# A change to a kernel

A Trainium2 kernel in raw Bass. Each change is traced through the code before it is run; then its result is given, and at the end why.

## The inputs

From the reference program:

~~~python
D_MODEL = 1024
BATCH = 1
SEQ = 256
DEPTH = 2
N_MIXERS = 2
HEAD_DIM = 64
N_HEADS = D_MODEL // HEAD_DIM
N_RWKV = (DEPTH + 1) // 2
N_MOBA = DEPTH // 2
DECAY_LORA = max(32, int(round(1.8 * D_MODEL ** 0.5 / 32)) * 32)
AAA_LORA = max(32, int(round(1.8 * D_MODEL ** 0.5 / 32)) * 32)
GATE_LORA = max(32, int(round(0.6 * D_MODEL ** 0.8 / 32)) * 32)
GN_EPS = HEAD_DIM * 1e-5
MOBA_BLOCK = 256
MOBA_TOPK = 3
Q_CHUNK = 128
ROPE_THETA = 10000.0
D_FF = -(-8 * D_MODEL // (3 * 256)) * 256
ALPHA = (2 * DEPTH) ** 0.25
BETA = (8 * DEPTH) ** -0.25
LN_EPS = 1e-5
DEPTH_2 = 4
N_MIXERS_2 = 3
N_A_LAYERS = (DEPTH_2 + 2) // 3
N_B_LAYERS = (DEPTH_2 + 1) // 3
N_C_LAYERS = DEPTH_2 // 3
RMS_EPS = 1e-6
CONV_W = 3
NA_HEAD_DIM = 64
NA_HEADS = D_MODEL // NA_HEAD_DIM
GRID_W = 64
NA_MAX_ROWS = 8
NA_COLS = 16
NA_QCOLS = 16
NA_SPAN = NA_QCOLS + NA_COLS
HYENA_ORDER = 2
HYENA_BANDS = 16
HYENA_EMB = 1 + 2 * HYENA_BANDS
HYENA_FILTER_HIDDEN = 64
HYENA_DECAY_TARGET = 1e-2
def setup_inputs(seed=0):
    out = dict(first_inputs(seed))
    for name, value in second_inputs(seed + 1).items():
        if name != "x":
            out[name + "_2"] = value
    return out
def setup_inputs(seed=0):
    import zlib
    import numpy as np
    out = dict(_drawn_inputs(seed))
    spreads = {}
    factors = {'rwkv_w1': 3.936,
     'rwkv_w2': 3.85,
     'rwkv_a0': 2.766,
     'rwkv_k_k': 3.86,
     'rwkv_gn_b': 5.739,
     'b_q_norm_g_2': 8.0,
     'b_k_norm_g_2': 8.0,
     'b_rpb_2': 36.557,
     'c_short_b_2': 6.875,
     'c_f_b1_2': 8.0,
     'c_f_b2_2': 8.0,
     'c_f_freq_2': 8.0}
    for name, (base, spread) in spreads.items():
        noise = np.random.default_rng([zlib.crc32(name.encode()), seed]).standard_normal(out[name].shape)
        drawn = base * np.exp(spread * noise) if base else spread * noise
        out[name] = __import__('jax').numpy.asarray(drawn.astype(out[name].dtype))
    for name, factor in factors.items():
        out[name] = (out[name] * factor).astype(out[name].dtype)
    return out
~~~

## The kernel

This version passes the check below. Parts that the changes do not touch are left out, as marked.

~~~python
from contextlib import ExitStack, contextmanager
import numpy as np
import concourse.bass as bass
from concourse import mybir
F32 = mybir.dt.float32
F32R = mybir.dt.float32r
BF16 = mybir.dt.bfloat16
U32 = mybir.dt.uint32
ALU = mybir.AluOpType
ACT = mybir.ActivationFunctionType
AX_X = mybir.AxisListType.X
P = 128
SEQ, D = 256, 1024
TT, KT = SEQ // P, D // P
# ... lines 15 to 30 left out
TWO_PI = 2.0 * np.pi
TWO_PI_HI = float(np.float32(TWO_PI))
# ... lines 33 to 38 stand in the diff
LAYER_NORMS = 4
class Tally:
# ... lines 41 to 51 left out
        before = dict(self.count)
# ... lines 53 to 60 left out
def program(nc, A, out, layers=LAYERS):
    ctx = ExitStack()
    quarters = sum(FFN_Q if kind == "ffn" else IN_Q + OUT_Q for kind in layers)
    def keep(name, shape, dtype=F32):
        return ctx.enter_context(nc.sbuf_tensor(name, shape, dtype))
    def sem(name):
        return ctx.enter_context(nc.semaphore(name))
    def scope(*tensors):
        with ExitStack() as s:
            return [s.enter_context(nc.sbuf_tensor(n, shape, (dtype or [F32])[0])) for n, shape, *dtype in tensors]
# ... lines 71 to 76 left out
    tok = keep("token_scratch", [P, TT, D])
    ident = keep("ident_sb", [P, P])
    identb = keep("identb_sb", [P, GROUP * P], BF16)
    taps = keep("taps_sb", [P, 2, 3, KT])
# ... lines 81 to 86 left out
    acc = ctx.enter_context(nc.psum_tensor("acc", [P, 4, 512], F32))
    aux = ctx.enter_context(nc.psum_tensor("aux", [P, 4, 512], F32))
    with ExitStack() as s:
        def rwkv(name, shape, dtype=F32):
            return s.enter_context(nc.sbuf_tensor(name, shape, dtype))
# ... lines 92 to 117 left out
    HH, HL, SILU, HM, FIRSTG = scope(
        ("hidden_hi", [P, FK, SEQ], F32R), ("hidden_lo", [P, FK, SEQ], F32R),
        ("silu_ff", [P, 2, TT, 256]), ("hidden_ff", [P, 2, TT, 256]), ("first_rms_gain", [P, D]))
    QTOK, KTOK, VTOK, QT, KTT2, SC, PR, PT, SUMS, NMAX, RSUM, ROPE, ROT, CAUSAL, QG, BIAS, BMASK, FLIP = scope(
        ("q_at", [P, TT, D]), ("k_at", [P, TT, D]), ("v_at", [P, TT, D]), ("q_turned", [P, KT, SEQ]),
# ... lines 123 to 125 left out
        ("causal_sb", [P, P], BF16), ("qk_gain", [P, 3, HD]), ("bias_at", [P, TT, HEADS, SEQ]),
        ("bias_mask", [P, TT, SEQ]), ("flip_sb", [P, P]))
# ... lines 128 to 146 stand in the diff
        "exp_ready", "scaled_ready",
        "group_turned", "group_copied", "pair_ready", "pair_masked", "pair2_ready", "level_ready", "level_masked", "level2_ready",
        "level_copied", "rhs_ready", "rhs_copied", "u_ready", "u_copied", "state_ready", "state_copied", "y_ready", "y_copied",
        "gate_ready",
        "silu_ready", "hidden_ready", "hidden_turned", "hidden_hi", "hidden_lo", "hidden_last",
# ... lines 152 to 158 stand in the diff
    W = (whi, wlo)
    def nth(q, at=None):
# ... lines 161 to 164 left out
    for n, kind in enumerate(layers):
# ... lines 166 to 169 left out
    def _(sp):
        sp.dma_start(XT, A["xT"]).then_inc(m["x_in"], 16)
        sp.dma_start(MU[:], A["mu"]).then_inc(m["x_in"], 16)
        for q in range(SLOTS):
            sp.dma_start(raw[:, q, :], A["weights"][q]).then_inc(w_full[q], 16)
            if q == 1:
                sp.dma_start(L1[:], A["lora1"]).then_inc(m["rwkv_in"], 16)
# ... lines 177 to 182 left out
        for q in range((rest + 1) * SLOTS, quarters):
            sp.wait_ge(w_lo[q % SLOTS], nth(q) - 1)
            sp.dma_start(raw[:, q % SLOTS, :], A["weights"][q]).then_inc(w_full[q % SLOTS], 16)
# ... lines 186 to 190 left out
    def _(pe):
        due = Tally(pe)
# ... lines 193 to 201 left out
        def block_tokens(q, pair, at=None):
# ... lines 203 to 207 left out
        def first_block(q, src, turn_after):
            turn(src, 0)
            for t in range(TT):
                for i in range(4):
                    if i % 2 == 0:
                        pe.wait_ge(m["operand_ready"], due(m["operand_ready"]))
                    if t == 0:
                        pe.wait_ge(w_lo[(q + i) % SLOTS], nth(q + i))
                    mm = part_tokens(q, i, 0, t)
                    if t == TT - 1:
# ... lines 218 to 224 stand in the diff
                    pe.wait_ge(m["operand_ready"], due(m["operand_ready"], 3 if i == 0 else 1))
                pe.wait_ge(w_lo[s], nth(q + i))
                for kk in range(2):
                    kt = 2 * i + kk
                    for c in range(4):
                        for x, w in PE_PASSES:
                            mm = pe.matmul(acc[:, 2 * pair + c // 2, (c % 2) * SEQ:(c % 2 + 1) * SEQ],
                                           W[w][:, s, kk * 512 + c * P:kk * 512 + (c + 1) * P], (ah, al)[x][:, kt, :],
# ... lines 233 to 238 stand in the diff
            steps += [(kt, t) for t in range(TT) for kt in range(tiles - 4, tiles)]
            seen = set()
# ... lines 241 to 256 left out
        def operand_steps():
            wait = lambda n: lambda: pe.wait_ge(m["operand_ready"], due(m["operand_ready"], n))
            return {(0, 0): wait(1), (0, 1): wait(2), (4, 1): wait(1)}
        def turn_tile(dst, src, flipped=False):
            return pe.matmul(dst, src, FLIP[:], start=True, stop=True) if flipped else pe.transpose(dst, src, ident[:])
        def turn(src, t, ready=1, flipped=False):
            if ready:
                pe.wait_ge(m["token_ready"], due(m["token_ready"], ready))
            for kt in range(KT):
                mm = turn_tile(aux[:, 2 * t + kt // 4, (kt % 4) * P:(kt % 4 + 1) * P], src[:, t, kt * P:(kt + 1) * P], flipped)
                if kt % 4 == 3:
                    mm.then_inc(m["turned"], 1)
        def rwkv(q):
# ... lines 270 to 274 left out
            def pair(q, first):
# ... lines 276 to 281 left out
            pe.wait_ge(m["rwkv_in"], due(m["rwkv_in"], 16))
# ... lines 283 to 293 left out
            pe.wait_ge(m["vec_in"], due(m["vec_in"], 16 * 9))
            pe.wait_ge(m["consts_in"], due(m["consts_in"], 16 * 2))
# ... lines 296 to 406 left out
            for t in range(TT):
                for c in range(2):
                    cs = slice(c * 512, (c + 1) * 512)
# ... lines 410 to 431 left out
        def attention(q, near):
# ... lines 433 to 439 left out
            for j in range(6):
# ... lines 441 to 446 left out
                if j == 4:
                    pe.wait_ge(m["qk_done"], due(m["qk_done"], 2))
                    if near:
                        pe.wait_ge(m["near_in"], due(m["near_in"], 16 * 3))
# ... lines 451 to 503 left out
        def conv(q):
            for t in range(TT):
                turn(tok, t)
            for j in range(6):
                if j >= 2:
                    freed = m["c_done"] if j < 4 else m["z_done"]
                    pe.wait_ge(freed, due(freed))
                block_channels(q + 4 * j, j % 2, operand_waits=(j == 0))
# ... lines 512 to 584 stand in the diff
                        for f in range(4):
# ... lines 586 to 591 stand in the diff
        for n, kind in enumerate(layers):
            {"rwkv": rwkv, "ffn": lambda q: ffn(q, n > LAYER_NORMS), "moba": lambda q: attention(q, False), "near": lambda q: attention(q, True),
             "conv": conv, "hyena": hyena}[kind](start[n])
    @block.scalar
    def _(act):
        due = Tally(act)
        def split(q, at=None):
# ... lines 599 to 602 left out
            act.activation(whi[:, s, :], raw[:, s, :], ACT.Copy).then_inc(w_hi[s], 1)
        def ahead(q, n, at=None):
            for k in range(n):
                if q + k + SLOTS < quarters:
                    split(q + k + SLOTS, at)
# ... lines 608 to 615 left out
        def residual(n, q):
            more = n < len(layers) - 1
            rms = more and n >= LAYER_NORMS - 1
            def square(t):
# ... lines 620 to 623 left out
                act.activation(tok[:, t, :], X[:, t, :], ACT.Square, accum_out=stat[:, 56 + t:57 + t]).then_inc(m["square_ready"], 1)
# ... lines 625 to 637 left out
        def rwkv(q):
# ... lines 639 to 650 left out
            act.activation(ah[:], MIX[0], ACT.Copy).then_inc(m["hi_ready"], 1)
# ... lines 652 to 656 left out
            act.activation(ah[:], MIX[1], ACT.Copy).then_inc(m["hi_ready"], 1)
            act.wait_ge(m["lora1_ready"], due(m["lora1_ready"]))
            act.activation(LA[0:LORA, :], aux[0:LORA, 1, 0:SEQ], ACT.Copy).then_inc(m["lora_mid"], 1)
# ... lines 660 to 664 left out
            act.activation(ah[:], MIX[1], ACT.Copy).then_inc(m["hi_ready"], 1)
# ... lines 666 to 672 left out
            for t in range(TT):
                act.wait_ge(m["cum_ready"], due(m["cum_ready"]))
                act.wait_ge(m["scaled_ready"], due(m["scaled_ready"]))
                for dst, b, sign in ((TMP[:, 0, :], 0, 1.0), (TMP[:, 1, :], 0, -1.0), (tok[:, 0, :], 2, 1.0)):
                    act.activation(dst.rearrange("p (c n) -> p c n", c=2), acc[:, b:b + 2, :], ACT.Exp, scale=sign).then_inc(m["exp_ready"], 1)
# ... lines 678 to 680 left out
            for g in range(HEADS // GROUP):
# ... lines 682 to 693 left out
                for c in range(TT):
                    act.wait_ge(m["rhs_ready"], due(m["rhs_ready"]))
                    act.activation(RHS[:], bank(c, 0)[:, 0:GROUP * HD], ACT.Copy).then_inc(m["rhs_copied"], 1)
                    act.wait_ge(m["u_ready"], due(m["u_ready"]))
                    act.activation(U[:, c, :], bank(c, 1)[:, 0:GROUP * HD], ACT.Copy).then_inc(m["u_copied"], 1)
# ... lines 699 to 703 left out
        def ffn(q):
# ... lines 705 to 709 left out
            def hidden_hi(dst, odd):
                act.wait_ge(m["hidden_turned"], due(m["hidden_turned"]))
                act.activation(dst, aux[:, odd, :].rearrange("p (k n) -> p k n", k=2), ACT.Copy).then_inc(m["hidden_hi"], 1)
# ... lines 713 to 721 left out
        def attention(q, near):
            for j in range(6):
                ahead(q + 4 * j, 4)
                if near and j < 4:
                    act.wait_ge(w_used[(q + 4 * j + 3) % SLOTS], nth(q + 4 * j + 3))
                    dst = (QTOK, KTOK)[j // 2]
# ... lines 728 to 730 left out
                    act.activation(ROT[:], acc[:, 2 * (j % 2):2 * (j % 2) + 2, :], ACT.Square).then_inc(m["qk_square"], 1)
                if j == 4:
                    for b in range(4):
                        act.wait_ge(m["qk_turned"], due(m["qk_turned"]))
                        act.activation(QT[:, 2 * b:2 * b + 2, :], aux[:, b, :], ACT.Copy).then_inc(m["qk_copied"], 1)
            for b in range(4):
                act.wait_ge(m["qk_turned"], due(m["qk_turned"]))
                act.activation(KTT2[:, 2 * b:2 * b + 2, :], aux[:, b, :], ACT.Copy).then_inc(m["qk_copied"], 1)
            def copy_probs(p):
                act.wait_ge(m["probs_turned"], due(m["probs_turned"]))
                if near:
                    act.activation(PT[:, p % 2, 0], aux[:, 0, :], ACT.Copy).then_inc(m["probs_copied_a"], 1)
                else:
                    act.activation(PT[:, p % 2, 0, 0, :], aux[:, 0, 0:SEQ], ACT.Copy)
                    act.activation(PT[:, p % 2, 0, 1, P:SEQ], aux[:, 0, SEQ + P:2 * SEQ], ACT.Copy).then_inc(m["probs_copied_a"], 1)
# ... lines 746 to 760 left out
        def conv(q):
            for j in range(6):
                ahead(q + 4 * j, 4)
                if j < 2:
                    act.wait_ge(w_used[(q + 4 * j + 3) % SLOTS], nth(q + 4 * j + 3))
                    act.activation(CT[:, 4 * j:4 * j + 4, :].rearrange("p (b k) n -> p b (k n)", b=2), acc[:, 2 * j:2 * j + 2, :], ACT.Copy)\
                       .then_inc(m["c_done"], 1)
                if j >= 4:
                    act.wait_ge(m["y_done"], due(m["y_done"]))
# ... lines 770 to 792 stand in the diff
            {"rwkv": rwkv, "ffn": ffn, "moba": lambda q: attention(q, False), "near": lambda q: attention(q, True),
# ... lines 794 to 796 left out
    def _(dve):
        due = Tally(dve)
        def split(q, at=None):
            s = q % SLOTS
            dve.wait_ge(w_hi[s], nth(q, at))
            dve.tensor_tensor(wlo[:, s, :], raw[:, s, :], whi[:, s, :].bitcast(F32), ALU.subtract).then_inc(w_lo[s], 1)
        def ahead(q, n, at=None):
            for k in range(n):
                if q + k + SLOTS < quarters:
                    split(q + k + SLOTS, at)
        def used(q, at=None):
            dve.wait_ge(w_used[q % SLOTS], nth(q, at))
        def step(instruction):
            instruction.then_inc(m["dve_step"], 1)
            dve.wait_ge(m["dve_step"], due(m["dve_step"]))
        def operand(t):
            for h in range(2):
                dve.wait_ge(m["hi_ready"], due(m["hi_ready"]))
                own = (slice(None), slice(4 * h, 4 * h + 4), slice(t * P, (t + 1) * P))
                dve.tensor_tensor(al[own], aux[:, 2 * t + h, :].rearrange("p (k n) -> p k n", n=P), ah[own].bitcast(F32), ALU.subtract)\
                   .then_inc(m["operand_ready"], 1)
# ... lines 818 to 820 left out
        def wide(v, shape, axis):
            return v.unsqueeze(axis).to_broadcast(shape)
        def by_head(x):
            return x.rearrange("p t (h d) -> p (t h) d", d=HD)
        def residual(n, q):
# ... lines 826 to 829 left out
            def add(t):
# ... lines 831 to 840 left out
            def norm(t):
                if layer_norm:
                    dve.wait_ge(m["residual_done"], TT * n + t + 1)
                    for c in range(2):
                        last = dve.bn_stats(stat[:, 32 + 6 * c:38 + 6 * c], X[:, t, c * 512:(c + 1) * 512])
                    step(last)
                    dve.bn_aggr(mom[:, t, :], stat[:, 32:44]).then_inc(m["ms_ready"], 1)
                    dve.wait_ge(m["rstd_ready"], due(m["rstd_ready"]))
                    step(dve.tensor_scalar(X[:, t, :], X[:, t, :], mom[:, t, 0:1], rstd[:, t:t + 1], ALU.subtract, ALU.mult))
                    step(dve.tensor_tensor(X[:, t, :], X[:, t, :], lng[:], ALU.mult))
                    dve.tensor_tensor(X[:, t, :], X[:, t, :], lnb[:], ALU.add)\
                       .then_inc(m["ln_done"] if rms else m["token_ready"] if more else m["y_final"], 1)
                if rms:
                    dve.wait_ge(m["rstd_ready"], due(m["rstd_ready"]))
                    dve.scalar_tensor_tensor(out=tok[:, t, :], in0=X[:, t, :], scalar=rstd[:, t:t + 1], in1=gain[:], op0=ALU.mult, op1=ALU.mult)\
                       .then_inc(m["token_ready"], 1)
            if n == 0:
                dve.wait_ge(m["res_in"], due(m["res_in"], 16))
            if layer_norm:
                dve.wait_ge(m["ln_in"], due(m["ln_in"], 32))
# ... lines 861 to 882 left out
        def rwkv(q):
# ... lines 884 to 942 left out
            for g in range(HEADS // GROUP):
# ... lines 944 to 949 left out
                for c in range(TT):
# ... lines 951 to 954 left out
                    for k in range(2):
                        two = bank(c, 1 + k).rearrange("p (h x n) -> p h x n", h=2, x=2)
# ... lines 957 to 961 left out
                for c in range(TT):
                    dve.wait_ge(m["pair2_ready"], due(m["pair2_ready"]))
                    for k in range(2):
                        two = bank(c, (3, 0)[k]).rearrange("p (h x n) -> p h x n", h=2, x=2)
# ... lines 966 to 998 left out
                dve.tensor_tensor(cols, cols, acc[:, 2 * t:2 * t + 2, :], ALU.mult).then_inc(m["token_ready"], 1)
# ... lines 1000 to 1019 left out
        def attention(q, near):
# ... lines 1021 to 1025 left out
            for j in range(6):
                ahead(q + 4 * j, 4)
                used(q + 4 * j + 3)
                dst, cs, banks = (QTOK, KTOK, VTOK)[j // 2], slice((j % 2) * 512, (j % 2 + 1) * 512), acc[:, 2 * (j % 2):2 * (j % 2) + 2, :]
# ... lines 1030 to 1081 left out
            def outputs(p):
                dve.wait_ge(m["o_ready"], due(m["o_ready"]))
                two = slice(2 * p, 2 * p + 2)
                step(dve.reciprocal(RSUM[:, :, two], SUMS[:, :, two]))
                for t in range(TT):
# ... lines 1087 to 1089 left out
                    if p == PAIRS - 1:
                        last.then_inc(m["token_ready"], 1)
# ... lines 1092 to 1102 left out
        def conv(q, layer):
            tap = lambda n, k: taps[:, layer, n, k:k + 1]
            for j in range(6):
# ... lines 1106 to 1108 left out
                part = lambda x: x[:, ks[0]:ks[-1] + 1, :]
                pairs = lambda x: part(x).rearrange("p (b k) n -> p b (k n)", b=2)
                if j >= 2:
                    used(q + 4 * j + 3)
                if j in (2, 3):
                    dve.wait_ge(m["c_done"], due(m["c_done"]))
                    dve.tensor_tensor(pairs(ZT), pairs(CT), banks, ALU.mult).then_inc(m["z_done"], 1)
# ... lines 1116 to 1123 left out
                    for k in ks:
                        last = dve.scalar_tensor_tensor(out=CV[:, k, 0:SEQ - 1], in0=ZT[:, k, 1:SEQ], scalar=tap(2, k), in1=CV[:, k, 0:SEQ - 1],
                                                        op0=ALU.mult, op1=ALU.add)
                    step(last)
                if j >= 4:
                    dve.tensor_tensor(pairs(YT), pairs(CV), banks, ALU.mult).then_inc(m["y_done"], 1)
                    dve.wait_ge(m["conv_hi_done"], due(m["conv_hi_done"]))
# ... lines 1131 to 1157 stand in the diff
                step(dve.tensor_scalar(ARG[:, 1, :], ARG[:, 1, :], -MAGIC, None, ALU.add))
# ... lines 1159 to 1167 stand in the diff
                src = lambda c: acc[:, 2 * (j % 2) + c // 2, (c % 2) * SEQ:(c % 2 + 1) * SEQ]
                tap = lambda n, c: TAPS3[:, n, 4 * j + c:4 * j + c + 1]
                for c in range(4):
                    last = dve.tensor_scalar(HCV[:, j % 2, c, :], src(c), tap(1, c), tap(3, c), ALU.mult, ALU.add)
                step(last)
                for c in range(4):
                    last = dve.scalar_tensor_tensor(out=HCV[:, j % 2, c, 1:SEQ], in0=src(c)[:, 0:SEQ - 1], scalar=tap(0, c),
                                                    in1=HCV[:, j % 2, c, 1:SEQ], op0=ALU.mult, op1=ALU.add)
                step(last)
                for c in range(4):
# ... lines 1178 to 1215 stand in the diff
        for n, kind in enumerate(layers):
            if kind == "conv":
# ... lines 1218 to 1224 left out
    def _(pool):
        due = Tally(pool)
        def load(dst, src, done):
            pool.dma_start(dst, src).then_inc(done, 16)
        def rsqrt(n):
            pool.wait_ge(m["ms_ready"], due(m["ms_ready"]))
            pool.tensor_tensor(rstd[:, 0:n], stat[:, 0:n], half[:, 0:n], ALU.pow).then_inc(m["rstd_ready"], 1)
        def power(t, mean_square, scale, eps):
            pool.tensor_scalar(stat[:, t:t + 1], mean_square, scale, eps, ALU.mult, ALU.add).then_inc(m["eps_added"], 1)
            pool.wait_ge(m["eps_added"], due(m["eps_added"]))
            pool.tensor_tensor(rstd[:, t:t + 1], stat[:, t:t + 1], half[:, 0:1], ALU.pow).then_inc(m["rstd_ready"], 1)
# ... lines 1236 to 1241 left out
        for dst, name in ((VEC, "vec"), ):
            load(dst[:], A[name].partition_broadcast(P), m["vec_in"])
        for dst, name in ((L2, "lora2"), (CUM, "cum"), (SPAN, "span"), (LMASK, "level_masks"), (STRICT, "strict"), (PICK, "pick"),
                          (G2, "g2a"), (G2b, "g2b")):
            load(dst[:], A[name], m["vec_in"])
        for dst, name in ((ident, "ident"), (taps, "taps")):
# ... lines 1248 to 1250 left out
        pool.wait_ge(m["consts_in"], due(m["consts_in"], 16 * 2))
        for h in range(GROUP):
            pool.tensor_copy(identb[:, h * P:(h + 1) * P], ident[:]).then_inc(m["identb_set"], 1)
        pool.wait_ge(m["halves_set"], due(m["halves_set"], 3))
        for _ in range(2):
# ... lines 1256 to 1268 left out
        def load_moba():
            load(ROPE[:], A["rope"], m["moba_in"])
            load(FLIP[:], A["causal"], m["causal_in"])
            pool.wait_ge(m["causal_in"], due(m["causal_in"], 16))
            pool.tensor_copy(CAUSAL[:], FLIP[:]).then_inc(m["causal_set"], 1)
        def load_near():
# ... lines 1275 to 1279 left out
            for r in range(ROWS):
                for s in range(ROWS):
# ... lines 1282 to 1284 left out
                    load(BIAS[of, r // 2, :, s * GRID_W:(s + 1) * GRID_W], src, m["bias_in"])
            pool.wait_ge(m["bias_in"], due(m["bias_in"], 16 * (1 + ROWS * ROWS)))
            for t in range(TT):
# ... lines 1288 to 1293 stand in the diff
            load(SKIP[:], A["f_skip"][0].partition_broadcast(P), m["hyena_in"])
            load(FW[0:EMB, 0, :], A["f_w1"], m["hyena_in"])
            load(FW[:, 1, :], A["f_w2"], m["hyena_in"])
            load(FW3[:], A["f_w3"][0], m["hyena_in"])
        def near():
# ... lines 1299 to 1308 stand in the diff
                if n < LAYER_NORMS:
                    pool.wait_ge(m["ms_ready"], due(m["ms_ready"]))
                    power(t, mom[:, t, 1:2], 1.0, LN_EPS)
                if rms:
                    pool.wait_ge(m["square_ready"], due(m["square_ready"]))
                    power(t, stat[:, 56 + t:57 + t], 1.0 / D, RMS_EPS)
            operands = sum(8 if kind in ("rwkv", "moba", "near", "hyena") else 4 for kind in layers[:n + 1])
            if n + 1 < len(layers):
                pool.wait_ge(m["operand_ready"], operands)
# ... lines 1318 to 1334 left out
def constants():
# ... lines 1336 to 1339 left out
    middle = i < P // 2
# ... lines 1341 to 1368 left out
    re, im, nyquist = np.cos(w), -np.sin(w), np.cos(np.pi * np.arange(SEQ))
    put = lambda a: np.concatenate([nyquist[:, None], a[:, 1:P]], 1)
    dft = np.stack([re[:, :P], re[:, P:], put(im), im[:, P:], im[:, :P], put(re)], 1)
# ... lines 1372 to 1426 left out
def kernel(**inputs):
# ... lines 1428 to 1431 left out
    A = {k: nc.dram_tensor(f"in_{k}", v.shape, mybir.dt.from_np(v.dtype), kind="ExternalInput").ap() for k, v in arrays.items()}
# ... lines 1433 to 1436 left out
~~~

## The check

Each version is built for the chip and then run in the instruction-level simulator with its race detector on. The run must end, and the outputs must be finite and agree with the reference within bounds. A version can fail by a data race, a semaphore race, a deadlock, NaN or inf, wrong values, a read of memory that it has not written, or a refusal by the build. The simulator fills memory that was never written with NaN and refuses most reads of bytes that still belong to an earlier tile.

## Change 1, to the kernel above

~~~diff
--- before.py
+++ after.py
@@ -33,6 +33,7 @@
 TWO_PI_LO = float(TWO_PI - TWO_PI_HI)
 PI_BELOW = 3.1415925
 ORDER, BANDS, FHID = 2, 16, 64
+SPECTRA = ((0, 0), (0, 1), (0, 5), (1, 4), (1, 3))
 EMB = 1 + 2 * BANDS
 IN_Q, OUT_Q, FFN_Q = 3 * D // 512 * 4, KT, FB * 4 + FK
 LAYERS = ("rwkv", "ffn", "moba", "ffn", "conv", "ffn", "near", "ffn", "hyena", "ffn", "conv", "ffn")
@@ -128,19 +129,19 @@
     OH, OL, CT, ZT, CV, YT = scope(
         ("conv_hi", [P, KT, SEQ], F32R), ("conv_lo", [P, KT, SEQ], F32R), ("c_conv", [P, KT, SEQ]),
         ("z_conv", [P, KT, SEQ]), ("conv_out", [P, KT, SEQ]), ("y_conv", [P, KT, SEQ]))
-    HV, HX1, HX2, HF, FR, EO, WIN, SKIP, RN, DFT, IDFT, EMBT, FW, FW3, TAPS3, FCOL, H1, ARG, ONES = scope(
+    HV, HX1, HX2, HF, FR, EO, WIN, SKIP, RN, DFT, IDFT, EMBT, FW, FW3, TAPS3, FCOL, H1, ARG, ONES, MINUS1 = scope(
         ("v_hy", [P, TT, D]), ("x1_hy", [P, TT, D]), ("x2_hy", [P, TT, D]), ("filter_freq", [P, 5, D]),
         ("taps_or_freq", [P, 4, D]), ("even_odd", [P, 4, D]), ("window_sb", [P, TT, D]), ("skip_sb", [P, D]),
         ("norm_hy", [P, D]), ("dft_sb", [P, TT, 6, P]), ("idft_sb", [P, 4, SEQ]), ("emb_sb", [EMB, SEQ]),
         ("f_w12", [FHID, 2, FHID]), ("f_w3_sb", [FHID, 2 * D]), ("taps3_sb", [P, 4, 3 * KT]), ("f_cols", [FHID, 3]),
-        ("hid_hy", [FHID, SEQ]), ("arg_hy", [FHID, 2, SEQ]), ("ones_sb", [P, P]))
+        ("hid_hy", [FHID, SEQ]), ("arg_hy", [FHID, 2, SEQ]), ("ones_sb", [P, P]), ("minus_one", [P, 1]))
     HCV = tok[:].rearrange("p b (k n) -> p b k n", n=SEQ)
     w_full = [sem(f"w_full{s}") for s in range(SLOTS)]
     w_hi = [sem(f"w_hi{s}") for s in range(SLOTS)]
     w_lo = [sem(f"w_lo{s}") for s in range(SLOTS)]
     w_used = [sem(f"w_used{s}") for s in range(SLOTS)]
     m = {n: sem(n) for n in (
-        "x_in", "rwkv_in", "vec_in", "gn_in", "consts_in", "res_in", "ln_in", "moba_in", "causal_in", "near_in", "bias_in", "hyena_in", "hyena2_in",
+        "x_in", "rwkv_in", "vec_in", "gn_in", "consts_in", "res_in", "ln_in", "moba_in", "causal_in", "near_in", "bias_in", "hyena_in", "taps2_in", "skip2_in",
         "halves_set", "presets", "ones_set", "identb_set", "causal_set", "bias_ready",
         "gain_in", "half_done", "residual_done", "ln_done", "square_ready", "eps_added", "ms_ready", "rstd_ready", "token_ready", "turned", "hi_ready", "operand_ready", "dve_step",
         "mix_f_ready", "mix_ready", "rkv_done", "lora1_ready", "lora_mid", "lora2_ready", "lora_out", "cum_ready", "span_ready",
@@ -152,7 +153,7 @@
         "in_done", "qk_square", "qk_summed", "qk_done", "qk_turned", "qk_copied", "scores_ready", "max_ready", "probs_ready",
         "probs_turned", "probs_copied_a", "probs_copied_v", "o_ready", "o_done",
         "c_done", "z_done", "y_done", "conv_hi_done", "conv_lo_done",
-        "mlp_ready", "arg_ready", "mlp_done", "filt_ready", "filt_done", "filt_abs", "eo_ready", "norm_ready", "freq_ready", "freq_done",
+        "mlp_ready", "arg_ready", "mlp_done", "filt_ready", "filt_done", "filt_abs", "eo_ready", "norm_ready", "norm_copied", "rn_ready", "freq_ready", "freq_done",
         "cv_ready", "cv_turned", "cv_copied", "dft_ready", "dft_done", "idft_ready", "idft_done",
         "y_final", "out_written")}
     PE_PASSES = ((0, 0), (0, 1), (1, 0))
@@ -218,7 +219,7 @@
                         mm.then_inc(w_used[(q + i) % SLOTS], 1)
                     elif i == turn_after:
                         turn(src, 1)
-        def block_channels(q, pair, operand_waits=False):
+        def block_channels(q, pair, operand_waits=False, after={}):
             for i in range(4):
                 s = (q + i) % SLOTS
                 if operand_waits and i % 2 == 0:
@@ -233,6 +234,8 @@
                                            start=(kt == 0 and c % 2 == 0 and (x, w) == (0, 0)),
                                            stop=(kt == KT - 1 and c % 2 == 1 and (x, w) == (1, 0)), skip_group_check=True)
                 mm.then_inc(w_used[s], 1)
+                if i in after:
+                    after[i]()
         def project(q, tiles, hi, lo, before, first=0):
             steps = [(kt, t) for t in (first, 1 - first) for kt in range(4)]
             steps += [(kt, t) for kt in range(4, tiles - 4) for t in range(TT)]
@@ -512,73 +515,82 @@
             ready = lambda: pe.wait_ge(m["conv_lo_done"], due(m["conv_lo_done"]))
             project(q + IN_Q, KT, OH, OL, {(0, 0): ready, (0, 1): ready})
         def hyena(q):
-            for t in range(TT):
-                turn(tok, t)
-            pe.wait_ge(m["hyena_in"], due(m["hyena_in"], 16 * 10))
-            pe.wait_ge(m["ones_set"], due(m["ones_set"]))
-            def filters(n):
-                for r in range(4):
-                    t, d = r // 2, r % 2
-                    if r >= 2:
-                        pe.wait_ge(m["filt_done"], due(m["filt_done"]))
-                    if n == 0 and r == 0:
-                        pe.wait_ge(m["mlp_done"], due(m["mlp_done"]))
-                    for c in range(2):
-                        mm = pe.matmul(aux[:, 2 * d + c, :], H1[:, t * P:(t + 1) * P], FW3[:, d * D + c * 512:d * D + (c + 1) * 512],
-                                       start=True, stop=True)
-                    mm.then_inc(m["filt_ready"], 1)
-            def spectrum(n):
-                pe.wait_ge(m["filt_done"], due(m["filt_done"], 2))
+            def mlp(k):
+                if k:
+                    pe.wait_ge(m["mlp_done"], due(m["mlp_done"]))
+                weights, x = (FW[:, 1, :], H1) if k else (FW[0:EMB, 0, :], EMBT)
+                pe.matmul(aux[0:FHID, 0, 0:SEQ], weights, x[:], start=True, stop=True).then_inc(m["mlp_ready"], 1)
+            def taps(r, pairs):
+                t, d = r // 2, r % 2
+                if r >= pairs:
+                    pe.wait_ge(m["filt_done"], due(m["filt_done"]))
+                for c in range(2):
+                    mm = pe.matmul(aux[:, 2 * (r % pairs) + c, :], H1[:, t * P:(t + 1) * P], FW3[:, d * D + c * 512:d * D + (c + 1) * 512],
+                                   start=True, stop=True)
+                mm.then_inc(m["filt_ready"], 1)
+            def freq(k, pairs):
+                part, mats = SPECTRA[k]
+                if k == 0:
+                    pe.wait_ge(m["filt_done"], due(m["filt_done"], pairs))
+                if k in (0, 3):
+                    pe.wait_ge(m["eo_ready"], due(m["eo_ready"]))
+                if k >= pairs:
+                    pe.wait_ge(m["freq_done"], due(m["freq_done"]))
+                for c in range(2):
+                    for t in range(TT):
+                        mm = pe.matmul(aux[:, 2 * (k % pairs) + c, :], DFT[:, t, mats, :], EO[:, 2 * part + t, c * 512:(c + 1) * 512],
+                                       start=(t == 0), stop=(t == TT - 1))
+                mm.then_inc(m["freq_ready"], 1)
+            def norm(pairs):
+                pe.wait_ge(m["freq_done"], due(m["freq_done"], pairs))
                 pe.wait_ge(m["filt_abs"], due(m["filt_abs"], 4))
                 for c in range(2):
                     for k in range(4):
                         mm = pe.matmul(aux[:, c, :], ONES[:], FR[:, k, c * 512:(c + 1) * 512], start=(k == 0), stop=(k == 3))
                 mm.then_inc(m["norm_ready"], 1)
-                pe.wait_ge(m["eo_ready"], due(m["eo_ready"], TT))
-                for r, (part, mats) in enumerate(((0, 0), (0, 1), (1, 4), (1, 3), (0, 5))):
-                    if r >= 1:
-                        pe.wait_ge(m["freq_done"], due(m["freq_done"]))
-                    for c in range(2):
-                        for t in range(TT):
-                            mm = pe.matmul(aux[:, 2 * ((r + 1) % 2) + c, :], DFT[:, t, mats, :], EO[:, 2 * part + t, c * 512:(c + 1) * 512],
-                                           start=(t == 0), stop=(t == TT - 1))
-                    mm.then_inc(m["freq_ready"], 1)
-                pe.wait_ge(m["freq_done"], due(m["freq_done"], 2))
-            pe.wait_ge(m["operand_ready"], due(m["operand_ready"], 4))
-            pe.matmul(aux[0:FHID, 0, 0:SEQ], FW[0:EMB, 0, :], EMBT[:], start=True, stop=True).then_inc(m["mlp_ready"], 1)
-            pe.wait_ge(m["mlp_done"], due(m["mlp_done"]))
-            pe.matmul(aux[0:FHID, 0, 0:SEQ], FW[:, 1, :], H1[:], start=True, stop=True).then_inc(m["mlp_ready"], 1)
-            filters(0)
-            spectrum(0)
             def turn_cv(j):
                 pe.wait_ge(m["cv_ready"], due(m["cv_ready"]))
-                if j >= 2:
+                if j:
                     pe.wait_ge(m["cv_copied"], due(m["cv_copied"]))
                 for t in range(TT):
                     for c in range(4):
-                        mm = pe.transpose(aux[:, 2 * (j % 2) + t, c * P:(c + 1) * P], HCV[:, j % 2, c, t * P:(t + 1) * P], ident[:])
+                        mm = pe.transpose(aux[:, 2 + t, c * P:(c + 1) * P], HCV[:, j % 2, c, t * P:(t + 1) * P], ident[:])
                 mm.then_inc(m["cv_turned"], 1)
-            for j in range(6):
-                block_channels(q + 4 * j, j % 2)
+            def dft(r):
+                f, c = r // 2, r % 2
+                for part, mat in enumerate((f, 2 + f)):
+                    for t in range(TT):
+                        mm = pe.matmul(acc[:, 2 * (r % 2) + part, :], DFT[:, t, mat, :], HV[:, t, c * 512:(c + 1) * 512],
+                                       start=(t == 0), stop=(t == TT - 1))
+                mm.then_inc(m["dft_ready"], 1)
+            for t in range(TT):
+                turn(tok, t)
+            pe.wait_ge(m["hyena_in"], due(m["hyena_in"], 16 * 10))
+            pe.wait_ge(m["ones_set"], due(m["ones_set"], 2))
+            def first_taps():
+                pe.wait_ge(m["mlp_done"], due(m["mlp_done"]))
+                taps(0, 1)
+            pieces = [lambda: mlp(0), lambda: mlp(1), first_taps] + [lambda r=r: taps(r, 1) for r in (1, 2, 3)]
+            pieces += [lambda k=k: freq(k, 1) for k in range(5)] + [lambda: norm(1)]
+            def middle(j):
                 if j:
                     turn_cv(j - 1)
+                pieces[2 * j]()
+            for j in range(6):
+                block_channels(q + 4 * j, j % 2, operand_waits=(j == 0), after={1: lambda: middle(j), 3: pieces[2 * j + 1]})
+            dft(0)
             turn_cv(5)
-            pe.wait_ge(m["cv_copied"], due(m["cv_copied"], 2))
             for n in range(ORDER):
-                if n:
-                    pe.wait_ge(m["hyena2_in"], due(m["hyena2_in"], 16 * 2))
-                    filters(n)
-                    spectrum(n)
-                    pe.wait_ge(m["idft_done"], due(m["idft_done"]))
-                for r in range(4):
-                    f, c = r // 2, r % 2
+                for r in range(1 - n, 4):
                     if r >= 2:
                         pe.wait_ge(m["dft_done"], due(m["dft_done"]))
-                    for part, mat in enumerate((f, 2 + f)):
-                        for t in range(TT):
-                            mm = pe.matmul(acc[:, 2 * (r % 2) + part, :], DFT[:, t, mat, :], HV[:, t, c * 512:(c + 1) * 512],
-                                           start=(t == 0), stop=(t == TT - 1))
-                    mm.then_inc(m["dft_ready"], 1)
+                    dft(r)
+                if n == 0:
+                    pe.wait_ge(m["norm_copied"], due(m["norm_copied"]))
+                    pe.wait_ge(m["cv_copied"], due(m["cv_copied"]))
+                    pe.wait_ge(m["taps2_in"], due(m["taps2_in"], 16))
+                    for r in range(2):
+                        taps(r, 2)
                 pe.wait_ge(m["dft_done"], due(m["dft_done"], 2))
                 for t in range(TT):
                     for c in range(2):
@@ -586,6 +598,14 @@
                             mm = pe.matmul(acc[:, 2 * t + c, :], IDFT[:, f, t * P:(t + 1) * P], FR[:, f, c * 512:(c + 1) * 512],
                                            start=(f == 0), stop=(f == 3))
                 mm.then_inc(m["idft_ready"], 1)
+                if n == 0:
+                    for r in range(2, 4):
+                        taps(r, 2)
+                    for k in range(5):
+                        freq(k, 2)
+                    norm(2)
+                    pe.wait_ge(m["idft_done"], due(m["idft_done"]))
+            pe.wait_ge(m["norm_copied"], due(m["norm_copied"]))
             for t in range(TT):
                 turn(tok, t)
             project(q + IN_Q, KT, ah, al, operand_steps())
@@ -770,23 +790,39 @@
                     act.activation(OH[:, 4 * (j - 4):4 * (j - 3), :], YT[:, 4 * (j - 4):4 * (j - 3), :], ACT.Copy).then_inc(m["conv_hi_done"], 1)
             ahead(q + IN_Q, OUT_Q - 4)
         def hyena(q):
+            def sine():
+                act.wait_ge(m["arg_ready"], due(m["arg_ready"]))
+                act.activation(H1[:], ARG[:, 0, :], ACT.Sin).then_inc(m["mlp_done"], 1)
             def absolute():
-                act.wait_ge(m["eo_ready"], due(m["eo_ready"], TT))
+                act.wait_ge(m["eo_ready"], due(m["eo_ready"], 2))
                 for k in range(4):
                     act.activation(FR[:, k, :], FR[:, k, :], ACT.Abs).then_inc(m["filt_abs"], 1)
-            for _ in range(2):
-                act.wait_ge(m["arg_ready"], due(m["arg_ready"]))
-                act.activation(H1[:], ARG[:, 0, :], ACT.Sin).then_inc(m["mlp_done"], 1)
+            two = lambda x: x.rearrange("p (c n) -> p c n", c=2)
+            def freq(k, pairs):
+                act.wait_ge(m["freq_ready"], due(m["freq_ready"]))
+                b = 2 * (k % pairs)
+                act.activation(two(HF[:, k, :]), aux[:, b:b + 2, :], ACT.Copy).then_inc(m["freq_done"], 1)
+            def norm():
+                act.wait_ge(m["norm_ready"], due(m["norm_ready"]))
+                act.activation(two(RN[:]), aux[:, 0:2, :], ACT.Copy).then_inc(m["norm_copied"], 1)
+            def copy_cv(j):
+                act.wait_ge(m["cv_turned"], due(m["cv_turned"]))
+                dst, c = (HV, HX1, HX2)[j // 2], j % 2
+                act.activation(dst[:, :, c * 512:(c + 1) * 512], aux[:, 2:4, :], ACT.Copy).then_inc(m["cv_copied"], 1)
+            nothing = lambda: None
+            pieces = [sine, sine, nothing, nothing, nothing, absolute] + [lambda k=k: freq(k, 1) for k in range(5)] + [norm]
+            for j in range(6):
+                ahead(q + 4 * j, 2)
+                if j:
+                    copy_cv(j - 1)
+                pieces[2 * j]()
+                ahead(q + 4 * j + 2, 2)
+                pieces[2 * j + 1]()
+            copy_cv(5)
             absolute()
-            for j in range(6):
-                ahead(q + 4 * j, 4)
-                if j:
-                    act.wait_ge(m["cv_turned"], due(m["cv_turned"]))
-                    dst, c = (HV, HX1, HX2)[(j - 1) // 2], (j - 1) % 2
-                    act.activation(dst[:, :, c * 512:(c + 1) * 512], aux[:, 2 * ((j - 1) % 2):2 * ((j - 1) % 2) + 2, :], ACT.Copy).then_inc(m["cv_copied"], 1)
-            act.wait_ge(m["cv_turned"], due(m["cv_turned"]))
-            act.activation(HX2[:, :, 512:D], aux[:, 2:4, :], ACT.Copy).then_inc(m["cv_copied"], 1)
-            absolute()
+            for k in range(5):
+                freq(k, 2)
+            norm()
             both_operands()
             ahead(q + IN_Q, OUT_Q - 4)
         for n, kind in enumerate(layers):
@@ -1131,27 +1167,8 @@
                     dve.tensor_tensor(part(OL), part(YT), part(OH).bitcast(F32), ALU.subtract).then_inc(m["conv_lo_done"], 1)
             ahead(q + IN_Q, OUT_Q - 4)
         def hyena(q):
-            dve.wait_ge(m["hyena_in"], due(m["hyena_in"], 16 * 10))
-            def filters():
-                for r in range(4):
-                    t, d = r // 2, r % 2
-                    dve.wait_ge(m["filt_ready"], due(m["filt_ready"]))
-                    dve.tensor_tensor(FR[:, 2 * d + t, :].rearrange("p (c n) -> p c n", c=2), aux[:, 2 * d:2 * d + 2, :],
-                                      WIN[:, t, :].rearrange("p (c n) -> p c n", c=2), ALU.mult).then_inc(m["filt_done"], 1)
-                dve.wait_ge(m["filt_done"], due(m["filt_done"], 4))
-                step(dve.tensor_tensor(FR[0:1, 0, :], FR[0:1, 0, :], FR[0:1, 2, :], ALU.add))
-                step(dve.memset(FR[0:1, 2, :], 0.0))
-                for t in range(TT):
-                    dve.tensor_tensor(EO[:, t, :], FR[:, t, :], FR[:, 2 + t, :], ALU.add)
-                    dve.tensor_tensor(EO[:, 2 + t, :], FR[:, t, :], FR[:, 2 + t, :], ALU.subtract).then_inc(m["eo_ready"], 1)
-                dve.wait_ge(m["norm_ready"], due(m["norm_ready"]))
-                dve.reciprocal(RN[:].rearrange("p (c n) -> p c n", c=2), aux[:, 0:2, :]).then_inc(m["freq_done"], 1)
-                for r in range(5):
-                    dve.wait_ge(m["freq_ready"], due(m["freq_ready"]))
-                    b = 2 * ((r + 1) % 2)
-                    dve.tensor_copy(HF[:, r, :].rearrange("p (c n) -> p c n", c=2), aux[:, b:b + 2, :]).then_inc(m["freq_done"], 1)
-                dve.wait_ge(m["freq_done"], due(m["freq_done"], 6))
-            for n in range(2):
+            two = lambda x: x.rearrange("p (c n) -> p c n", c=2)
+            def argument(n):
                 dve.wait_ge(m["mlp_ready"], due(m["mlp_ready"]))
                 step(dve.tensor_scalar(ARG[:, 0, :], aux[0:FHID, 0, 0:SEQ], FCOL[:, n:n + 1], FCOL[:, 2:3], ALU.add, ALU.mult))
                 step(dve.tensor_scalar(ARG[:, 1, :], ARG[:, 0, :], 1.0 / TWO_PI, MAGIC, ALU.mult, ALU.add))
@@ -1159,9 +1176,20 @@
                 for c in (-TWO_PI_HI, -TWO_PI_LO):
                     step(dve.scalar_tensor_tensor(out=ARG[:, 0, :], in0=ARG[:, 1, :], scalar=c, in1=ARG[:, 0, :], op0=ALU.mult, op1=ALU.add))
                 dve.tensor_scalar(ARG[:, 0, :], ARG[:, 0, :], PI_BELOW, -PI_BELOW, ALU.min, ALU.max).then_inc(m["arg_ready"], 1)
-            filters()
-            for j in range(6):
-                ahead(q + 4 * j, 4)
+            def window(r, pairs):
+                t, d = r // 2, r % 2
+                b = 2 * (r % pairs)
+                dve.wait_ge(m["filt_ready"], due(m["filt_ready"]))
+                dve.tensor_tensor(two(FR[:, 2 * d + t, :]), aux[:, b:b + 2, :], two(WIN[:, t, :]), ALU.mult).then_inc(m["filt_done"], 1)
+            def even_odd():
+                dve.wait_ge(m["filt_done"], due(m["filt_done"], 4))
+                step(dve.tensor_tensor(FR[0:1, 0, :], FR[0:1, 0, :], FR[0:1, 2, :], ALU.add))
+                step(dve.memset(FR[0:1, 2, :], 0.0))
+                for k, op in enumerate((ALU.add, ALU.subtract)):
+                    for t in range(TT):
+                        last = dve.tensor_tensor(EO[:, 2 * k + t, :], FR[:, t, :], FR[:, 2 + t, :], op)
+                    last.then_inc(m["eo_ready"], 1)
+            def convolve(j):
                 used(q + 4 * j + 3)
                 if j >= 2:
                     dve.wait_ge(m["cv_turned"], due(m["cv_turned"]))
@@ -1178,38 +1206,54 @@
                     last = dve.scalar_tensor_tensor(out=HCV[:, j % 2, c, 0:SEQ - 1], in0=src(c)[:, 1:SEQ], scalar=tap(2, c),
                                                     in1=HCV[:, j % 2, c, 0:SEQ - 1], op0=ALU.mult, op1=ALU.add)
                 last.then_inc(m["cv_ready"], 1)
+            def last_taps():
+                window(3, 1)
+                even_odd()
+            dve.wait_ge(m["hyena_in"], due(m["hyena_in"], 16 * 10))
+            nothing = lambda: None
+            pieces = [lambda: argument(0), lambda: argument(1)] + [lambda r=r: window(r, 1) for r in range(3)] + [last_taps] + [nothing] * 6
+            for j in range(6):
+                ahead(q + 4 * j, 2)
+                pieces[2 * j]()
+                ahead(q + 4 * j + 2, 2)
+                pieces[2 * j + 1]()
+                convolve(j)
             due(m["cv_turned"], 2)
+            dve.wait_ge(m["freq_done"], due(m["freq_done"], 5))
             for n in range(ORDER):
-                if n:
-                    filters()
                 for r in range(4):
                     f, c = r // 2, r % 2
                     cs = slice(c * 512, (c + 1) * 512)
                     re, im = acc[:, 2 * (r % 2), :], acc[:, 2 * (r % 2) + 1, :]
                     dve.wait_ge(m["dft_ready"], due(m["dft_ready"]))
                     dve.tensor_tensor(FR[:, f, cs], re, HF[:, f, cs], ALU.mult)
-                    dve.tensor_tensor(EO[:, 0, cs], im, HF[:, 2 + f, cs], ALU.mult)
-                    dve.tensor_tensor(FR[:, 2 + f, cs], re, HF[:, 2 + f, cs], ALU.mult)
-                    step(dve.tensor_tensor(EO[:, 1, cs], im, HF[:, 1 if f else 4, cs], ALU.mult))
+                    dve.tensor_tensor(EO[:, 0, cs], im, HF[:, 3 + f, cs], ALU.mult)
+                    dve.tensor_tensor(FR[:, 2 + f, cs], re, HF[:, 3 + f, cs], ALU.mult)
+                    step(dve.tensor_tensor(EO[:, 1, cs], im, HF[:, 1 if f else 2, cs], ALU.mult))
                     dve.tensor_tensor(FR[:, f, cs], FR[:, f, cs], EO[:, 0, cs], ALU.subtract)
                     dve.tensor_tensor(FR[:, 2 + f, cs], FR[:, 2 + f, cs], EO[:, 1, cs], ALU.add).then_inc(m["dft_done"], 1)
                     dve.wait_ge(m["dft_done"], due(m["dft_done"]))
                 if n:
-                    dve.wait_ge(m["hyena2_in"], due(m["hyena2_in"], 32))
+                    dve.wait_ge(m["skip2_in"], due(m["skip2_in"], 16))
+                step(dve.tensor_tensor(HV[:], HV[:], wide(SKIP[:], [P, TT, D], 1), ALU.mult))
+                dve.wait_ge(m["idft_ready"], due(m["idft_ready"]))
+                if n == 0:
+                    for r in range(4):
+                        window(r, 2)
+                    even_odd()
+                    dve.wait_ge(m["cv_copied"], due(m["cv_copied"], 6))
+                dve.wait_ge(m["rn_ready"], due(m["rn_ready"]))
                 for t in range(TT):
-                    step(dve.tensor_tensor(EO[:, 2 + t, :], HV[:, t, :], SKIP[:], ALU.mult))
-                dve.wait_ge(m["idft_ready"], due(m["idft_ready"]))
-                for t in range(TT):
-                    step(dve.tensor_tensor(EO[:, t, :].rearrange("p (c n) -> p c n", c=2), acc[:, 2 * t:2 * t + 2, :],
-                                           RN[:].rearrange("p (c n) -> p c n", c=2), ALU.mult))
-                    step(dve.tensor_tensor(EO[:, t, :], EO[:, t, :], EO[:, 2 + t, :], ALU.add))
+                    step(dve.tensor_tensor(two(tok[:, t, :]), acc[:, 2 * t:2 * t + 2, :], two(RN[:]), ALU.mult))
+                    step(dve.tensor_tensor(tok[:, t, :], tok[:, t, :], HV[:, t, :], ALU.add))
                     if n == 0:
-                        last = dve.tensor_tensor(HV[:, t, :], EO[:, t, :], HX1[:, t, :], ALU.mult)
-                        if t == TT - 1:
-                            last.then_inc(m["idft_done"], 1)
-                            dve.wait_ge(m["idft_done"], due(m["idft_done"]))
+                        last = dve.tensor_tensor(HV[:, t, :], tok[:, t, :], HX1[:, t, :], ALU.mult)
                     else:
-                        dve.tensor_tensor(tok[:, t, :], EO[:, t, :], HX2[:, t, :], ALU.mult).then_inc(m["token_ready"], 1)
+                        dve.tensor_tensor(tok[:, t, :], tok[:, t, :], HX2[:, t, :], ALU.mult).then_inc(m["token_ready"], 1)
+                if n == 0:
+                    last.then_inc(m["idft_done"], 1)
+                    dve.wait_ge(m["idft_done"], due(m["idft_done"]))
+                    dve.wait_ge(m["freq_done"], due(m["freq_done"], 5))
             both_operands()
             ahead(q + IN_Q, OUT_Q - 4)
         convs = 0
@@ -1288,6 +1332,8 @@
                 pool.tensor_tensor(BIAS[:, t], BIAS[:, t], BMASK[:, t, :].unsqueeze(1).to_broadcast([P, HEADS, SEQ]), ALU.add)\
                     .then_inc(m["bias_ready"], 1)
         def load_hyena():
+            pool.memset(MINUS1[:], -1.0).then_inc(m["ones_set"], 1)
+            pool.wait_ge(m["ones_set"], due(m["ones_set"]))
             pool.memset(ONES[:], 1.0).then_inc(m["ones_set"], 1)
             for dst, name in ((WIN, "window"), (DFT, "dft"), (IDFT, "idft"), (EMBT, "emb"), (TAPS3, "taps3"), (FCOL, "f_cols")):
                 load(dst[:], A[name], m["hyena_in"])
@@ -1299,10 +1345,15 @@
             for _ in range(4):
                 rsqrt(16)
         def hyena():
+            def reciprocal():
+                pool.wait_ge(m["norm_copied"], due(m["norm_copied"]))
+                pool.tensor_tensor(RN[:], RN[:], MINUS1[:].to_broadcast([P, D]), ALU.pow).then_inc(m["rn_ready"], 1)
             pool.wait_ge(m["filt_done"], due(m["filt_done"], 4))
-            load(FW3[:], A["f_w3"][1], m["hyena2_in"])
+            load(FW3[:], A["f_w3"][1], m["taps2_in"])
+            reciprocal()
             pool.wait_ge(m["idft_done"], due(m["idft_done"]))
-            load(SKIP[:], A["f_skip"][1].partition_broadcast(P), m["hyena2_in"])
+            load(SKIP[:], A["f_skip"][1].partition_broadcast(P), m["skip2_in"])
+            reciprocal()
         def norms(n):
             rms = LAYER_NORMS - 1 <= n < len(layers) - 1
             for t in range(TT):
~~~

### Trace

1. Hunks in order.
 - `SPECTRA`: five (part, mats) pairs in a new order.
 - Scope: adds `MINUS1` [P,1]. Semaphores: `hyena2_in` splits into `taps2_in` and `skip2_in`; `norm_copied` and `rn_ready` are new.
 - `block_channels`: gains `after` callbacks.
 - PE `hyena`: mlp, taps, freq and norm are cut into pieces run inside the six blocks; round 2 uses `pairs=2`. `turn_cv` always uses aux banks 2 and 3.
 - ACT `hyena`: `freq` copies to HF and `norm` copies to RN move here from DVE.
 - DVE `hyena`: new order, HF indices changed, skip product in place in HV, sums in tok.
 - Pool: sets MINUS1, loads FW3 and SKIP on separate semaphores, raises RN to -1 twice.

2. HF indices. The old rows were (0,0),(0,1),(1,4),(1,3),(0,5); the new rows are (0,0),(0,1),(0,5),(1,4),(1,3). Old `HF[2+f]` becomes `HF[3+f]`, and old row 4 becomes row 2 in `HF[:, 1 if f else 2, cs]`. Rows 0 to 2 use part 0, rows 3 and 4 part 1. `even_odd` signals once after both adds (EO 0, 1) and once after both subtracts (EO 2, 3), and PE waits at k = 0 and k = 3. These agree.

3. Does mlp(0) overwrite aux bank 0 too early, now that the wait for 4 operands is gone? It runs after block 0's i = 1. The i = 0 wait covers 3 operands, and `operand` reads bank `2 * t + h` in order, so bank 0 has been read. The i = 2 wait takes the fourth before `turn_cv` touches banks 2 and 3.

4. Pieces, first trips. Block 0: mlp(0), then mlp(1) waits `mlp_done` 1; ACT `sine` follows `argument(0)`. Block 1: `turn_cv(0)` waits `cv_ready` 1, which DVE gives after `argument(1)`, already fed by mlp(1). `first_taps` waits `mlp_done` 2. ACT takes `ahead(...,2)`, `copy_cv(j-1)`, then its piece, and everything it needs has been issued earlier on PE. No cycle appears; the body of the ACT split is left out.

5. Pieces, middle and last. Taps 1 to 3 wait `filt_done` 1, 2, 3 on banks 0 and 1; `freq(0,1)` waits 4 and `eo_ready` 1. Freq 1 to 4 wait `freq_done` 1 to 4, and norm(1) waits 5 and `filt_abs` 4. `turn_cv(j)` waits `cv_copied` j, and the later single wait makes 6. Round 2: taps 2 and 3 wait `filt_done` 5 and 6, `freq(0,2)` waits 8; freq 2 to 4 wait `freq_done` 6 to 8, norm(2) waits 10. The tallies close.

6. acc. Block j >= 2 reuses the pair convolved at j-2; `turn_cv(j-2)` inside block j-1 waited its `cv_ready`. `dft(0)` writes banks 0 and 1, last read by `convolve(4)`, covered by `turn_cv(4)` in block 5. `dft(1)` writes banks 2 and 3 after `turn_cv(5)`.

7. FR and EO in the n = 0 products. DVE first waits `freq_done` 5, so EO is free. norm(1) reads FR on PE, but it stands ahead of `dft(0)`; the Trainium skill's TensorE page says MATMULs complete in program order, so `dft_ready` 1 implies norm(1) finished.

8. tok and HV. `HCV` is a view of tok; DVE waits `cv_copied` 6 before writing tok, which follows the last transpose. The in-place `HV * SKIP` comes after all four `dft_ready`, so every matmul read of HV is over. Both close.

9. FW3 and taps of round 2. Pool reloads FW3 after `filt_done` 4, and PE waits `taps2_in` 16. Taps 0 and 1 fill aux banks 0 to 3 after `norm_copied` 1 and `cv_copied` 6. Windows wait `idft_ready`, so FR is no longer read by the inverse transform.

10. MINUS1: Pool sets it and waits `ones_set` 1 before it goes on; PE waits 2, covering ONES. `ALU.pow` on Pool already serves `rstd`; both operands are SBUF. The space grows by one small column and the semaphores by three; no full total can be formed.

11. RN across rounds. There is one RN buffer. Round 1: ACT `norm()` writes RN and increments `norm_copied` to 1; Pool rewrites RN in place and increments `rn_ready` to 1; DVE waits it and reads RN twice, at t = 0 and t = 1. Round 2: ACT writes RN again. What holds that write behind those reads? ACT's only wait there is `act.wait_ge(m["norm_ready"], due(m["norm_ready"]))`, value 2.

12. Follow `norm_ready` 2 backwards. PE norm(2) waits `freq_done` 10 and `filt_abs` 8, both from ACT. Those need `eo_ready` 3 and 4 from DVE's second `even_odd`, and `filt_done` 8 from its windows. In DVE's n = 0 trip the order is windows, `even_odd()`, the `cv_copied` wait, the `rn_ready` wait, then `tensor_tensor(two(tok[:, t, :]), acc..., two(RN[:]), ALU.mult)`. The signals feeding norm(2) are all sent before the RN reads.

13. Does PE's `idft_done` wait close it? That signal does follow the RN reads, but `pe.wait_ge(m["idft_done"], ...)` is written after `norm(2)`, so norm(2) issues without it. ACT's second norm has no `idft_done` or `rn_ready` wait of its own. The ACT and PE `hyena` bodies are printed in full in the diff at this point, so no hidden line supplies one.

14. Could ordering come through Pool? Its first `reciprocal()` reads and writes RN after `norm_copied` 1, yet neither ACT nor PE waits `rn_ready`. ACT's second RN write is therefore unordered against Pool's first power as well. The Trainium skill's architecture page says engines run in parallel and synchronize only through semaphores. Five spectra of four matmuls plus the norm's eight probably let DVE finish first in time, but that is duration and not an order.

15. Remaining places. HF's second write follows `freq_ready` after `eo_ready` 3, past DVE's n = 0 products, so it is ordered. n = 1's first `dft` waits `idft_done`, which covers HV and acc. SKIP is reloaded after `idft_done`, and DVE waits `skip2_in`. The final turns wait `norm_copied` 2.

16. Weighing. Values and tallies agree, and no deadlock, illegal operand or uninitialized read was found. The one fault is structural on every schedule: the second ACT copy into RN has no semaphore path from DVE's first-round reads or Pool's first power. The likely first failure is the race detector reporting RN, with values probably correct if timing alone decided.

Verdict before the run: it fails with a data race (chance of passing: 8 in 100).

### Result

The version failed with a data race.

~~~text
RaceCondition: Single-core race (core 0)
WRITE(norm_hy) without proper synchronization with prior op WRITE(norm_hy) which is Pool instruction #129, but this WRITE is only synchronized with Pool instructions through #126.
Prior Instruction I-13349 :  PL TensorTensor wait:S[norm_copied]>=1 out=[dt.float32@norm_hy_set:[[1024, 128], [1, 1024]]] in=[dt.float32@norm_hy_set:[[1024, 128], [1, 1024]], dt.float32@minus_one_set:[[1, 128], [0, 1024]]] op=AluOpType.pow  update:S[rn_ready]++1
Current Instruction I-10215 : ACT Activation wait:S[norm_ready]>=2 out=[dt.float32@norm_hy_set:[[1024, 128], [1, 1024]]] in=[dt.float32@aux_set:[[2048, 128], [1, 1024]], 0, 1, 0] func=ActivationFunctionType.Copy  update:S[norm_copied]++1
~~~

## Trying a fix

Step 14 found the reported pair: Pool's `pow` in the first `reciprocal()` (#129, `rn_ready`) against ACT's second copy into `norm_hy`, which waits `norm_ready` 2; Pool is known only through #126. A path is needed behind DVE's reads too (steps 11 to 13); moving PE's `idft_done` wait supplies both.

~~~diff
--- before.py
+++ after.py
@@ -604,6 +604,6 @@
                     for k in range(5):
                         freq(k, 2)
+                    pe.wait_ge(m["idft_done"], due(m["idft_done"]))
                     norm(2)
-                    pe.wait_ge(m["idft_done"], due(m["idft_done"]))
             pe.wait_ge(m["norm_copied"], due(m["norm_copied"]))
             for t in range(TT):
~~~

`norm_ready` 2 now follows `idft_done` 1, which DVE sends after its `rn_ready` wait and both RN reads, so Pool's power and the reads precede ACT's copy. DVE reaches that signal without needing norm(2), and waits for the second five `freq_done` only afterwards, so no cycle appears. Counts and space stay unchanged. The remaining risk is a later fault, or wrong values from the new reciprocal, hidden until now. Chance of passing: 88 in 100.

The patched version passed the check.

The run confirms that one moved wait closes the reported pair and that no cycle follows; the patched version was not run on a chip. The patch cures the fault: the second copy now follows Pool's power and DVE's two reads. It gives up the overlap of the eight `norm(2)` matmuls with DVE's end of round 1, where only ACT's copy had to be held.

## Why change 1 failed

A buffer that another engine refills in a later round needs a semaphore path from its last in-place rewrite and its last read to the refill; the arrival of the refill's own input is enough only where that input is itself ordered after both. The rule comes from the skill's statement that engines synchronize only through semaphores. The old kernel had DVE write and read `RN` itself, with `freq_done` and `step` waits between, and no Pool step.

On a chip nothing holds the second copy back either; whether timing would ever let it overtake is not run.

The trace in hindsight. The forecast before the first run was right. Steps 11 to 14 decided it: step 12 on what is sent before DVE's `rn_ready` wait, and step 14 on Pool's first power. Step 14's remark on timing was a guess. The failing run confirms the missing order against Pool; it does not test the DVE reads, which the message does not name, and the patched version orders both at once, so neither run tests them alone.

To carry over. When an in-place step on a buffer moves to another engine and the buffer is refilled in a later round, check that some signal the refill waits on is ordered after that step and after the last read. The arrival of its own input serves only where it is so ordered, as `norm_ready` 2 is in the patched version.
